# Reordering of vector, scalar and tensor engine work around the first head pair, the last attention head, the post-mixer norm and the final token scaling

A Trainium2 kernel in raw Bass, reviewed for correctness before it was run.

## The reference

~~~python
import jax, jax.numpy as jnp
from jax import lax
import numpy as np
D_MODEL = 2048
BATCH = 1
SEQ = 512
DEPTH = 1
CHUNK = 64
D_MIX = D_MODEL
N_ATTN_HEADS = 16
HEAD_DIM = 64
D_ATTN = N_ATTN_HEADS * HEAD_DIM
D_RNN = D_MIX - D_ATTN
N_RNN_BLOCKS = 16
RNN_BLOCK = D_RNN // N_RNN_BLOCKS
RNN_CONV_W = 4
RG_C = 8.0
D_FF = 3 * D_MODEL
FFN_CONV_W = 3
Q_BLOCK = 128
EPS = 1e-6
D_IN = 3 * D_ATTN + N_ATTN_HEADS + 2 * D_RNN
SPLITS = (D_ATTN, 2 * D_ATTN, 3 * D_ATTN, 3 * D_ATTN + N_ATTN_HEADS, 3 * D_ATTN + N_ATTN_HEADS + D_RNN)
kernel_name = "fox_rglru_hymba_sandwich_block"
def rmsnorm(x, g):
    xf = x.astype(jnp.float32)
    y = xf * lax.rsqrt(jnp.mean(xf * xf, axis=-1, keepdims=True) + EPS)
    return (y * g.astype(jnp.float32)).astype(x.dtype)
def causal_dwconv(x, w, b):
    K = w.shape[0]
    S = x.shape[1]
    xp = jnp.pad(x, ((0, 0), (K - 1, 0), (0, 0)))
    return sum(xp[:, k:k + S] * w[k] for k in range(K)) + b
def forgetting_attention(q, k, v, log_f):
    S = q.shape[1]
    c = jnp.cumsum(log_f, axis=1).transpose(0, 2, 1)
    scale = HEAD_DIM ** -0.5
    outs = []
    for i in range(S // Q_BLOCK):
        q0 = i * Q_BLOCK
        kv_len = q0 + Q_BLOCK
        qb = q[:, q0:kv_len].astype(jnp.float32)
        kb = k[:, :kv_len].astype(jnp.float32)
        vb = v[:, :kv_len].astype(jnp.float32)
        logits = (jnp.einsum('bqhd,bkhd->bhqk', qb, kb) * scale
                  + c[:, :, q0:kv_len, None] - c[:, :, None, :kv_len])
        qpos = q0 + jnp.arange(Q_BLOCK)
        kpos = jnp.arange(kv_len)
        logits = jnp.where(kpos[None, :] <= qpos[:, None], logits, -jnp.inf)
        p = jax.nn.softmax(logits, axis=-1)
        outs.append(jnp.einsum('bhqk,bkhd->bqhd', p, vb).astype(v.dtype))
    return jnp.concatenate(outs, axis=1)
def rg_lru(x, w_a, b_a, w_x, b_x, lam):
    B, S, _ = x.shape
    xf = x.astype(jnp.float32)
    xb = xf.reshape(B, S, N_RNN_BLOCKS, RNN_BLOCK)
    r = jax.nn.sigmoid(jnp.einsum('bsni,nij->bsnj', xb, w_a.astype(jnp.float32)).reshape(B, S, D_RNN) + b_a)
    i_g = jax.nn.sigmoid(jnp.einsum('bsni,nij->bsnj', xb, w_x.astype(jnp.float32)).reshape(B, S, D_RNN) + b_x)
    log_a = -RG_C * r * jax.nn.softplus(-lam.astype(jnp.float32))
    a = jnp.exp(log_a)
    mult = jnp.sqrt(-jnp.expm1(2.0 * log_a))
    mult = jnp.where(jnp.arange(S)[None, :, None] == 0, 1.0, mult)
    bterm = mult * i_g * xf
    def combine(left, right):
        a1, b1 = left
        a2, b2 = right
        return a1 * a2, a2 * b1 + b2
    _, h = lax.associative_scan(combine, (a, bterm), axis=1)
    return h.astype(x.dtype)
def hybrid_mixer(h, w_in, b_forget, conv_rnn_w, conv_rnn_b, w_rg_a, b_rg_a, w_rg_x, b_rg_x,
                 rg_lambda, norm_attn_out, norm_rnn_out, w_out):
    B, S, _ = h.shape
    proj = h @ w_in
    q, k, v, f_logit, x_rnn, g_rnn = jnp.split(proj, SPLITS, axis=-1)
    q = q.reshape(B, S, N_ATTN_HEADS, HEAD_DIM)
    k = k.reshape(B, S, N_ATTN_HEADS, HEAD_DIM)
    v = v.reshape(B, S, N_ATTN_HEADS, HEAD_DIM)
    log_f = jax.nn.log_sigmoid((f_logit + b_forget).astype(jnp.float32))
    y_attn = forgetting_attention(q, k, v, log_f).reshape(B, S, D_ATTN)
    x_rnn = causal_dwconv(x_rnn, conv_rnn_w, conv_rnn_b)
    y_rnn = rg_lru(x_rnn, w_rg_a, b_rg_a, w_rg_x, b_rg_x, rg_lambda) * jax.nn.gelu(g_rnn)
    y = jnp.concatenate([rmsnorm(y_attn, norm_attn_out), rmsnorm(y_rnn, norm_rnn_out)], axis=-1)
    return y @ w_out
def conv_gated_mlp(h, w_gate, w_up, conv_ffn_w, conv_ffn_b, w_down):
    g = causal_dwconv(h @ w_gate, conv_ffn_w, conv_ffn_b)
    return (jax.nn.gelu(g) * (h @ w_up)) @ w_down
def setup_inputs(seed: int = 0) -> dict:
    key = jax.random.key(seed)
    ks = jax.random.split(key, 24)
    f32 = jnp.float32
    nrm = lambda k, shape, s: jax.random.normal(k, shape, f32) * s
    gain = lambda k, shape: 1.0 + 0.02 * jax.random.normal(k, shape, f32)
    L = DEPTH
    u = jax.random.uniform(ks[10], (L, D_RNN), f32, 0.9, 0.999)
    a0 = u ** (1.0 / RG_C)
    rg_lambda = jnp.log(a0) - jnp.log1p(-a0)
    return {
        "x": jax.random.normal(ks[0], (BATCH, SEQ, D_MODEL), f32),
        "norm_mix_pre": gain(ks[1], (L, D_MODEL)),
        "w_in": nrm(ks[2], (L, D_MODEL, D_IN), D_MODEL ** -0.5),
        "b_forget": 2.0 + 0.5 * jax.random.normal(ks[3], (L, N_ATTN_HEADS), f32),
        "conv_rnn_w": nrm(ks[4], (L, RNN_CONV_W, D_RNN), RNN_CONV_W ** -0.5),
        "conv_rnn_b": nrm(ks[5], (L, D_RNN), 0.01),
        "w_rg_a": nrm(ks[6], (L, N_RNN_BLOCKS, RNN_BLOCK, RNN_BLOCK), RNN_BLOCK ** -0.5),
        "b_rg_a": nrm(ks[7], (L, D_RNN), 0.01),
        "w_rg_x": nrm(ks[8], (L, N_RNN_BLOCKS, RNN_BLOCK, RNN_BLOCK), RNN_BLOCK ** -0.5),
        "b_rg_x": nrm(ks[9], (L, D_RNN), 0.01),
        "rg_lambda": rg_lambda,
        "norm_attn_out": gain(ks[11], (L, D_ATTN)),
        "norm_rnn_out": gain(ks[12], (L, D_RNN)),
        "w_out": nrm(ks[13], (L, D_MIX, D_MODEL), D_MIX ** -0.5),
        "norm_mix_post": gain(ks[14], (L, D_MODEL)),
        "norm_ffn_pre": gain(ks[15], (L, D_MODEL)),
        "w_gate": nrm(ks[16], (L, D_MODEL, D_FF), D_MODEL ** -0.5),
        "w_up": nrm(ks[17], (L, D_MODEL, D_FF), D_MODEL ** -0.5),
        "conv_ffn_w": nrm(ks[18], (L, FFN_CONV_W, D_FF), FFN_CONV_W ** -0.5),
        "conv_ffn_b": nrm(ks[19], (L, D_FF), 0.01),
        "w_down": nrm(ks[20], (L, D_FF, D_MODEL), D_FF ** -0.5),
        "norm_ffn_post": gain(ks[21], (L, D_MODEL)),
    }
def reference(x, norm_mix_pre, w_in, b_forget, conv_rnn_w, conv_rnn_b, w_rg_a, b_rg_a, w_rg_x,
              b_rg_x, rg_lambda, norm_attn_out, norm_rnn_out, w_out, norm_mix_post, norm_ffn_pre,
              w_gate, w_up, conv_ffn_w, conv_ffn_b, w_down, norm_ffn_post):
    for l in range(DEPTH):
        h = rmsnorm(x, norm_mix_pre[l])
        y = hybrid_mixer(h, w_in[l], b_forget[l], conv_rnn_w[l], conv_rnn_b[l], w_rg_a[l], b_rg_a[l],
                         w_rg_x[l], b_rg_x[l], rg_lambda[l], norm_attn_out[l], norm_rnn_out[l], w_out[l])
        x = x + rmsnorm(y, norm_mix_post[l])
        h = rmsnorm(x, norm_ffn_pre[l])
        y = conv_gated_mlp(h, w_gate[l], w_up[l], conv_ffn_w[l], conv_ffn_b[l], w_down[l])
        x = x + rmsnorm(y, norm_ffn_post[l])
    return x
_drawn_inputs = setup_inputs
def setup_inputs(seed=0):
    import zlib
    import numpy as np
    out = dict(_drawn_inputs(seed))
    spreads = {}
    factors = {'b_rg_a': 26.838,
     'b_rg_x': 8.0,
     'norm_attn_out': 16.333,
     'norm_rnn_out': 17.232,
     'norm_mix_post': 3.389,
     'norm_ffn_pre': 3.309,
     'conv_ffn_b': 22.862,
     'norm_ffn_post': 16.402}
    for name, (base, spread) in spreads.items():
        noise = np.random.default_rng([zlib.crc32(name.encode()), seed]).standard_normal(out[name].shape)
        drawn = base * np.exp(spread * noise) if base else spread * noise
        out[name] = __import__('jax').numpy.asarray(drawn.astype(out[name].dtype))
    for name, factor in factors.items():
        out[name] = (out[name] * factor).astype(out[name].dtype)
    return out
~~~

## The kernel before

This version passed the check below.

Parts that the change does not touch are left out, as marked.

~~~python
from contextlib import ExitStack
import concourse.bass as bass
from concourse import mybir
F32 = mybir.dt.float32
F32R = mybir.dt.float32r
ALU = mybir.AluOpType
ACT = mybir.ActivationFunctionType
AXX = mybir.AxisListType.X
P = 128
S = 512
D = 2048
KT = D // P
DA = 1024
NP = DA // P
HD = 64
RG_C = 8.0
FF = 3 * D
FT = FF // P
QT = S // P
UK = 8
UW = UK * P
EPS = 1e-6
SCALE = HD ** -0.5
NEG = -1e30
PER_PAIR = 10
U_MIX = 2
U_OUT = U_MIX + PER_PAIR * NP
U_FF = U_OUT + 2 * KT
U_DOWN = U_FF + 4 * FT
PLAIN = 6
NS = FT - PLAIN
U_FAST = U_FF + 4 * PLAIN
U_HID = U_FAST + 7 * NS
HS = S // 2
GROUPS = 4
PER_GROUP = FT // 2
NU = U_DOWN + GROUPS * PER_GROUP
N_OUT, N_FF, N_FAST, N_HID = U_OUT - U_MIX, U_FF - U_MIX, U_FAST - U_MIX, U_HID - U_MIX
MORE_MIX = (32, 32)
MORE = (32, 64)
COLS = {}
# ... lines 42 to 47 left out
NPAR = _n
S_SEGS = [(3, 0, 0, 0), (2, 1, 0, 512), (0, 1, 384, 896), (1, 2, 0, 1024)]
S_COL = {q: c for q, _, _, c in S_SEGS}
T_SEGS = [(0, 0, 0, 0), (1, 1, 0, 512), (3, 1, 384, 896), (2, 2, 0, 1024)]
T_COL = {j: c for j, _, _, c in T_SEGS}
T_BANKS = [(0, 512), (512, 512), (1024, 256)]
CAUSAL = 1280
X_CHUNKS = ((0, 1), (1, 2), (2, 4), (4, 6), (6, 8), (8, 10), (10, 12), (12, 14), (14, KT))
Q_, K_, X_, G_, V_ = range(5)
OPENING = 4
PAIR_ORDER = tuple(2 * t + h for t in (X_, Q_, K_, V_, G_) for h in range(2))
FIRST_ORDER = (2 * X_ + 1, 2 * Q_ + 1, 2 * K_ + 1, 2 * V_ + 1, 2 * G_, 2 * G_ + 1)
OUT_OPEN = ((0, 1, 2, 3), (4, 5, 6, 8), (9, 10, 11, 12), (13, 14, 15, 7))
OUT_PARTS = (((0, 0, 4, 0),), ((0, 4, 7, 0), (1, 0, 1, 3)), ((1, 1, 5, 0),), ((1, 5, 8, 0), (0, 7, 8, 3)))
Y_ORDER = (0, 1, 2, 3, 4, 5, 6, 8, 9, 10, 11, 12, 13, 14, 7, 15)
AFTER_Y = 2 * KT
OPEN = 8
LINE = 64
# ... lines 66 to 85 left out
def block_kernel(nc, xT, par_d, weights, gate_w, out):
    negc_d = nc.dram_tensor("negc", [2 * NP, S], F32, kind="Internal").ap()
    h_d = nc.dram_tensor("h_spill", [FT, P, S], F32, kind="Internal").ap()
    with ExitStack() as ctx:
        def sb_in(stack, name, shape, dt=F32):
            return stack.enter_context(nc.sbuf_tensor(name, [P, *shape], dt))
        def sb(name, shape, dt=F32):
            return sb_in(ctx, name, shape, dt)
        def sem(name):
            return ctx.enter_context(nc.semaphore(name))
# ... lines 96 to 110 left out
        banks = [ctx.enter_context(nc.psum_tensor(f"bank{i}", [P, S], F32)) for i in range(8)]
        PJ, SB, PT = banks[0:2], banks[2:5], banks[5:8]
        HEAD_BANKS = (SB, PT)
        OUT_BANKS = ((SB[0], SB[1]), (SB[2], PJ[1]), (PJ[0], PT[0]), (PT[1], PT[2]))
        DOWN_BANKS = (banks[0:4], banks[4:8])
# ... lines 116 to 256 left out
        def by_head(bank):
            return bank[:].rearrange("p (j e d) -> p j e d", j=QT, e=2)
        def y_tile(i):
            return y_a[:, i] if i < 2 else y_b[:, i - 2]
        def h_half(t, s, kt=None):
            r = 4 * s if kt is None else 4 * s + 2 * kt
            return t[:, r:r + (4 if kt is None else 2), HS:S]
# ... lines 264 to 271 left out
        RAW_OF = (lambda i: raw[:, 0], lambda i: raw_s24[:], lambda i: raw_s1[:, i % 2], lambda i: raw_s3[:],
# ... lines 273 to 372 left out
        def _(pool):
            pool.dma_start(gw[:], gate_w[0]).then_inc(gw_landed, 16)
            pool.memset(eps[:], EPS)
            pool.memset(ones[:], 1.0).then_inc(consts_set, 1)
            pool.memset(ident[:], 0.0).then_inc(zeros_set, 1)
            pool.memset(mask[:], 0.0).then_inc(zeros_set, 1)
            pool.memset(xr[:, 0:4], 0.0).then_inc(zeros_set, 1)
            pool.memset(acc[:], 0.0).then_inc(zeros_set, 1)
            pool.memset(acc_b[:], 0.0).then_inc(zeros_set, 1)
            pool.memset(pick[:], 0.0).then_inc(zeros_set, 1)
# ... lines 383 to 388 left out
            pool.affine_select(out=mask[:], in_=mask[:], compare_op=ALU.is_ge, fill=NEG, base=0,
                               pattern=[[-1, P]], channel_multiplier=1).then_inc(consts_set, 1)
            pool.wait_ge(sum_done, 1)
            pool.memset(acc[:], 0.0).then_inc(sums_cleared, 1)
            pool.memset(acc_b[:], 0.0).then_inc(sums_cleared, 1)
            pool.wait_ge(negc_ready, 1)
# ... lines 395 to 446 left out
        def _(act):
# ... lines 448 to 451 left out
            def split_down(n, s):
                act.wait_ge(raw_landed[s], (n - s) * 8 + (N_FAST * 8 + 16 + MORE[s]))
                act.wait_ge(unit_used, n + (N_HID - 1))
                act.activation(wd_hi[s], raw[:, s], ACT.Copy).then_inc(hi_done, 1)
            def split_h(n, s, ku, first=False):
                if first:
                    act.wait_ge(h_landed[ku % 12], ku // 12 * 16 + 16)
# ... lines 459 to 461 left out
            def root(n, bank, dst, width=D):
                act.wait_ge(sum_done, n)
                act.activation(dst, bank[:], ACT.Sqrt, scale=1.0 / width, bias=eps[:, 0:1]).then_inc(std_done, 1)
            def column_roots(n, sums):
                act.wait_ge(sum_done, n)
                act.activation(cols[:, 0], sums[:, 0:QT], ACT.Sqrt, scale=1.0 / D, bias=eps[:, 0:1]).then_inc(
                    std_done, 1)
            def pt_his(n, e):
                for b, (c, w) in enumerate(T_BANKS):
                    act.wait_ge(pt_done, n * 3 + (b + 1))
                    act.activation(pt_hi[e][:, c:c + w], HEAD_BANKS[e][b][:, 0:w], ACT.Copy).then_inc(pt_hi_done, 1)
            def exps(n, i0, i1):
                for i, (qt, _, _, c) in list(enumerate(S_SEGS))[i0:i1]:
                    act.wait_ge(max_done, n * 4 + (i + 1))
# ... lines 476 to 504 left out
                    act.activation(y_low[:, e], bank[HD:], ACT.Copy).then_inc(ylo_done, 1)
            def attention_square(p):
                act.wait_ge(ya_taken, p * 2)
                act.activation(sq[:, 0], tile_of(y_t, p - 1), ACT.Square).then_inc(ysq_done, 1)
            def recurrent_square(p):
                act.wait_ge(yr_done, p)
                act.activation(sq[:, 1], tile_of(y_t, p + (NP - 1)), ACT.Square).then_inc(ysq_done, 1)
            def pair(p, first):
                u = p * PER_PAIR
                split(u + 1, 1, MORE_MIX)
                if first:
                    pt_his(p * 2 - 2, 0)
                    exps(p * 2 - 1, 0, 4)
                else:
                    exps(p * 2 - 1, 2, 4)
                split(u + 2, 0, MORE_MIX)
                gelu(p)
                split(u + 3, 1, MORE_MIX)
                pt_his(p * 2 - 1, 1)
                split(u + 4, 0, MORE_MIX)
                gate_weights(p)
                if first:
                    split(u + 5, 1, MORE_MIX)
                    high_of(q_hi, ev, q_taken, p, q_hi_done)
                    attention_low(p, PJ[0], PJ[1])
                    high_of(xc_hi, xc, xc_done, p, xc_hi_done)
                else:
                    high_of(xc_hi, xc, xc_done, p, xc_hi_done)
                    split(u + 5, 1, MORE_MIX)
                    high_of(q_hi, ev, q_taken, p, q_hi_done)
                    attention_low(p, PJ[0], PJ[1])
# ... lines 536 to 615 left out
            for e, bank in enumerate((PT[0], PT[2])):
                act.activation(negc[:, e], bank[:], ACT.Copy).then_inc(negc_copied, 1)
            exps(0, 0, 4)
            v_his(1)
            split(10, 0, MORE_MIX)
            act.wait_ge(lam_ready, 1)
            act.wait_ge(negc_stored, 16)
            gate_exponentials(1)
            gate_root(1)
            pair(1, True)
            with act.Fori(2, NP) as p:
                pair(p, False)
            def y_hi(k):
                act.activation(act_hi[:, k], y_t[:, k], ACT.Copy, scale=col("g_y", k)).then_inc(act_hi_done, 1)
            act.wait_ge(unit_used, N_OUT - 1)
            for k in range(7):
                y_hi(k)
            exps(2 * NP - 1, 2, 4)
            split(N_OUT + 1, 1, (32, 48))
            y_hi(8)
            gelu(NP)
            split(N_OUT + 2, 0)
            pt_his(2 * NP - 1, 1)
            for k in (9, 10, 11, 12, 13, 14):
                y_hi(k)
            split(N_OUT + 3, 1)
            attention_low(NP, PJ[0], PT[0])
            act.wait_ge(ya_taken, 2 * NP)
            y_hi(NP - 1)
            split(N_OUT + 4, 0)
            attention_square(NP)
            act.wait_ge(yr_done, NP)
            y_hi(KT - 1)
            recurrent_square(NP)
            split(N_OUT + 5, 1)
            split(N_OUT + 6, 0)
            root(2, PT[1], rms_a[:], DA)
            root(3, PT[2], rms_b[:], DA)
            def out_square(t):
                act.wait_ge(o_done, t + 1)
                act.activation(sq[:, 0], o1[:], ACT.Square).then_inc(osq_done, 1)
            split(N_OUT + 7, 1)
            split(N_OUT + 8, 0)
# ... lines 659 to 670 left out
            column_roots(4, SB[2])
            def x1_tile(k):
                act.wait_ge(x1_done, k + 1)
                act.activation(act_hi[:, k], x1[:, k], ACT.Copy, scale=col("g_ffn", k)).then_inc(act_hi_done, 1)
                act.activation(og[:, k], x1[:, k], ACT.Square).then_inc(x1sq_done, 1)
                act.dma_start(out[:, k], x1[:, k]).then_inc(x1_stored, 16)
            def gelu_gate(j):
# ... lines 678 to 685 left out
            def gain_x1(k):
                act.wait_ge(act_split, AFTER_Y + k + KT // 2 + 1)
                for n in (k, k + KT // 2):
                    ins = act.activation(x1[:, n], x1[:, n], ACT.Copy, scale=col("g_ffn", n))
                ins.then_inc(x1_gained, 1)
            def t_hi(k):
                act.wait_ge(t_formed, k + 1)
                act.activation(tsum[:, :, 0, k], sq[:].rearrange("p a (b n) -> p (a b) n", n=HS), ACT.Copy).then_inc(
                    t_hi_done, 1)
            def last_tap(j):
# ... lines 696 to 784 left out
            split_h(1, 1, 1, True)
            def both(n, s, ku, first=False):
                split_down(n, s)
                split_h(n, s, ku, first)
# ... lines 789 to 819 left out
            def scale_last(i):
                act.wait_ge(y_r_done, i + 1)
                act.activation(y_tile(i)[:, 3 * S:], DOWN_BANKS[1][i][:], ACT.Copy, scale=y_r[:, i:i + 1]).then_inc(
                    y_scaled_a, 1)
            def token_root(i):
# ... lines 825 to 838 left out
        def _(dve):
# ... lines 840 to 855 left out
            def invert_root(n, dst, src, inverted):
                dve.wait_ge(std_done, n)
                dve.reciprocal(dst, src).then_inc(rms_set, 1)
                dve.wait_ge(rms_set, inverted)
            def invert_columns():
                dve.wait_ge(std_done, 4)
                chain(dve.reciprocal(cols[:, 1], cols[:, 0]))
                shape = [P, QT, P]
# ... lines 864 to 877 left out
            def lambda_terms():
# ... lines 879 to 884 left out
                dve.tensor_scalar(lam4[:], lt[:, 4], RG_C / 2, None, ALU.mult)
                dve.tensor_scalar(lam8[:], lt[:, 4], -RG_C, None, ALU.mult).then_inc(lam_ready, 1)
            H = 2 * NP
            def forget_logits():
# ... lines 889 to 899 left out
            def forget_logs():
# ... lines 901 to 904 left out
                dve.scalar_tensor_tensor(out=f_x, in0=f_p, scalar=-2.0, in1=f_x, op0=ALU.mult,
                                         op1=ALU.add).then_inc(f_logs, 1)
            def forget_sums():
                dve.wait_ge(f_back, 1)
                dve.tensor_tensor_scan(tt[0:H], st[0:H], PT[1][0:H], 0.0, ALU.mult, ALU.subtract).then_inc(
                    negc_ready, 1)
            def pt_los(n, e):
                for b, (c, w) in enumerate(T_BANKS):
                    dve.wait_ge(pt_hi_done, n * 3 + (b + 1))
                    dve.tensor_tensor(pt_lo[e][:, c:c + w], HEAD_BANKS[e][b][:, 0:w], word(pt_hi[e][:, c:c + w]),
                                      ALU.subtract).then_inc(pt_split, 1)
            def logits(n, e, p, i0, i1):
                if e:
                    dve.wait_ge(pt_done, n * 3)
# ... lines 919 to 923 left out
                for i, (qt, b, bc, c) in list(enumerate(S_SEGS))[i0:i1]:
# ... lines 925 to 930 left out
                    else:
                        ins.then_inc(s_taken, 1)
                        dve.wait_ge(s_taken, n * 3 + (b + 1))
                    diag = sm[:, c + w - P:c + w]
                    chain(dve.tensor_tensor(diag, diag, mask[:], ALU.add))
                    dve.tensor_reduce(stats[:, 0, i:i + 1], sm[:, c:c + w], AXX, ALU.max, negate=True).then_inc(
                        max_done, 1)
            def probabilities(n):
                dve.wait_ge(exp_done, n * 4 + 4)
                chain(dve.reciprocal(stats[:, 2], stats[:, 1]))
                for i, (qt, _, _, c) in enumerate(S_SEGS):
                    seg = sm[:, c:c + P * (qt + 1)]
                    ins = dve.tensor_scalar(seg, seg, stats[:, 2, i:i + 1], None, ALU.mult)
                ins.then_inc(probs_ready, 1)
            def v_out(p):
                bank = SB[2] if isinstance(p, int) and p == 0 else PJ[1]
# ... lines 947 to 969 left out
            def recurrent_out(p):
                dve.wait_ge(gel_done, p)
                dve.tensor_tensor(tile_of(y_t, p + (NP - 1)), w2[:], gel[:], ALU.mult).then_inc(yr_done, 1)
            def attention_out(p, a, b):
                for e, bank in enumerate((a, b)):
                    dve.wait_ge(ylo_done, p * 2 - 1 + e)
                    h = slice(HD * e, HD * e + HD)
                    dve.tensor_tensor(tile_of(y_t, p - 1, h), bank[0:HD], y_low[:, e], ALU.add).then_inc(ya_taken, 1)
            def add_squares(p, last=False):
                for e, a in enumerate((acc, acc_b)):
                    dve.wait_ge(ysq_done, p * 2 - 1 + e)
                    ins = dve.tensor_tensor(a[:], a[:], sq[:, e], ALU.add)
                    ins.then_inc(ynorm_ready, 1) if last else chain(ins)
            def x_out(p):
                dve.wait_ge(unit_used, 5 if isinstance(p, int) and p == 0 else p * PER_PAIR + 2)
                dve.tensor_tensor(xr[:, 4:], PJ[1][:], rms[:], ALU.mult).then_inc(x_taken, 1)
            def convolution(p):
# ... lines 987 to 989 left out
                for tap in (2, 1, 0):
                    ins = dve.scalar_tensor_tensor(out=xc[:], in0=xr[:, 1 + tap:1 + tap + S],
                                                   scalar=col("conv_w", p + tap * NP), in1=xc[:], op0=ALU.mult,
                                                   op1=ALU.add)
                    chain(ins) if tap else ins.then_inc(xc_done, 1)
            def low_of(dst, src, hi, hi_sem, p, done):
                dve.wait_ge(hi_sem, p + 1)
                dve.tensor_tensor(dst[:], src[:], word(hi[:]), ALU.subtract).then_inc(done, 1)
            def q_out(p):
                dve.wait_ge(unit_used, 6 if isinstance(p, int) and p == 0 else p * PER_PAIR + 4)
                dve.tensor_tensor(ev[:], SB[0][:], rms[:], ALU.mult).then_inc(q_taken, 1)
            def k_out(p):
                dve.wait_ge(unit_used, 7 if isinstance(p, int) and p == 0 else p * PER_PAIR + 6)
                dve.wait_ge(q_split, p + 1)
                dve.tensor_tensor(ev[:], SB[1][:], rms[:], ALU.mult).then_inc(k_taken, 1)
            def g_out(p):
                dve.wait_ge(unit_used, p * PER_PAIR)
                dve.wait_ge(k_split, p)
                dve.tensor_tensor(ev[:], PJ[0][:], rms[:], ALU.mult).then_inc(g_taken, 1)
            def pair(p, first):
                u = p * PER_PAIR
                split(u + 1, 1)
                if first:
                    pt_los(p * 2 - 2, 0)
                    logits(p * 2 - 1, 1, p - 1, 0, 4)
                else:
                    logits(p * 2 - 1, 1, p - 1, 2, 4)
                split(u + 2, 0)
                probabilities(p * 2 - 1)
                g_out(p)
                if not first:
                    decay(p)
                split(u + 3, 1)
                x_out(p)
                pt_los(p * 2 - 1, 1)
                if first:
                    decay(p)
                    split(u + 4, 0)
                    recurrence(p)
                    split(u + 5, 1)
                else:
                    recurrence(p)
                    split(u + 4, 0)
                recurrent_out(p)
                if first:
                    q_out(p)
                    low_of(q_lo, ev, q_hi, q_hi_done, p, q_split)
                    attention_out(p, PJ[0], PJ[1])
                convolution(p)
                low_of(gw_lo, gw, gw_hi, gw_hi_done, p, gw_split)
                low_of(xc_lo, xc, xc_hi, xc_hi_done, p, xc_split)
                if not first:
                    split(u + 5, 1)
                    q_out(p)
                    low_of(q_lo, ev, q_hi, q_hi_done, p, q_split)
                    attention_out(p, PJ[0], PJ[1])
                add_squares(p)
                split(u + 6, 0)
                k_out(p)
                low_of(k_lo, ev, k_hi, k_hi_done, p, k_split)
                split(u + 7, 1)
                logits(p * 2, 0, p, 0, 4)
                probabilities(p * 2)
                split(u + 8, 0)
# ... lines 1054 to 1105 left out
            invert_root(1, rms[:], std, 1)
            forget_logits()
            x_out(0)
            convolution(0)
            split(7, 1)
            forget_negabs()
            low_of(xc_lo, xc, xc_hi, xc_hi_done, 0, xc_split)
            q_out(0)
            forget_logs()
            low_of(q_lo, ev, q_hi, q_hi_done, 0, q_split)
            split(8, 0)
            k_out(0)
            low_of(k_lo, ev, k_hi, k_hi_done, 0, k_split)
            forget_sums()
            v_out(0)
            split(9, 1)
            logits(0, 0, 0, 0, 4)
            probabilities(0)
            v_los(1)
            split(10, 0)
            dve.wait_ge(sums_cleared, 2)
            pair(1, True)
            with dve.Fori(2, NP) as p:
                chain.loop(p - 2, 10 + 2 + 5 + 5 + 3 + 2)
                pair(p, False)
                chain.end_loop(NP - 2)
            def y_lo(k):
                dve.wait_ge(act_hi_done, KT + Y_ORDER.index(k) + 1)
                dve.scalar_tensor_tensor(out=act_lo[:, k], in0=y_t[:, k], scalar=col("g_y", k), in1=word(act_hi[:, k]),
                                         op0=ALU.mult, op1=ALU.subtract).then_inc(act_split, 1)
            for k in (0, 1, 2, 3):
                y_lo(k)
            logits(2 * NP - 1, 1, NP - 1, 2, 4)
            split(N_OUT + 1, 1)
            y_lo(4)
            probabilities(2 * NP - 1)
            y_lo(5)
            y_lo(6)
            g_out(NP)
            y_lo(8)
            split(N_OUT + 2, 0)
            pt_los(2 * NP - 1, 1)
            for k in (9, 10, 11, 12, 13, 14):
                y_lo(k)
            split(N_OUT + 3, 1)
            decay(NP)
            attention_out(NP, PJ[0], PT[0])
            y_lo(NP - 1)
            split(N_OUT + 4, 0)
            recurrence(NP)
            recurrent_out(NP)
            y_lo(KT - 1)
            add_squares(NP, True)
            split(N_OUT + 5, 1)
            split(N_OUT + 6, 0)
# ... lines 1161 to 1164 left out
            def out_tile(t, s, after_taken=None):
                first, second = OUT_BANKS[s]
                last = isinstance(t, int) and t == KT - 1
                if isinstance(t, int) and t == 0:
                    dve.wait_ge(unit_used, N_OUT + 4)
                else:
                    dve.wait_ge(unit_used, t * 2 + (N_OUT + 1 if last else N_OUT + 2))
                chain(dve.tensor_tensor(o1[:], first[:], rms_a[:], ALU.mult))
                if last:
                    dve.wait_ge(unit_used, t * 2 + (N_OUT + 2))
                dve.tensor_tensor(o2[:], second[:], rms_b[:], ALU.mult).then_inc(wo_taken, 1)
                if after_taken:
                    after_taken()
                dve.wait_ge(wo_taken, t + 1)
                dve.tensor_tensor(o1[:], o1[:], o2[:], ALU.add).then_inc(o_done, 1)
                dve.wait_ge(o_done, t + 1)
                dve.tensor_scalar(tile_of(og, t), o1[:], col("g_post", t), None, ALU.mult)
                dve.wait_ge(osq_done, t + 1)
                ins = dve.tensor_tensor(acc[:], acc[:], sq[:, 0], ALU.add)
                ins.then_inc(osum_ready, 1) if last else chain(ins)
            out_tile(0, 0, lambda: split(N_OUT + 8, 0))
            out_tile(1, 1)
            split(N_OUT + 9, 1)
            out_tile(2, 2)
            split(N_OUT + 10, 0)
            out_tile(3, 3)
            with dve.Fori(1, 3) as i:
                chain.loop(i - 1, 8)
                for m in range(4):
                    split(i * 8 + (N_OUT + 2 * m + 3), 1)
                    out_tile(i * 4 + m, m)
                    split(i * 8 + (N_OUT + 2 * m + 4), 0)
                chain.end_loop(2)
            for t in range(KT - 4, KT - 1):
                split(N_OUT + 2 * t + 3, 1)
                out_tile(t, t % 4)
                split(N_OUT + 2 * t + 4, 0)
            out_tile(KT - 1, 3)
            split(N_FF + 1, 1)
            invert_columns()
            dve.wait_ge(res_landed, 16 * KT)
            def x1_tile(k):
                dve.tensor_tensor(og[:, k], og[:, k], PT[2][:], ALU.mult).then_inc(og_scaled, 1)
                dve.wait_ge(og_scaled, k + 1)
                dve.tensor_tensor(x1[:, k], x1[:, k], og[:, k], ALU.add).then_inc(x1_done, 1)
            def x1_lo(k):
                dve.wait_ge(x1_done, k + 1)
                lo_of_scaled(k, x1, "g_ffn", 2 * KT + k)
            dve.wait_ge(spread_done, 1)
            for k in range(KT):
                x1_tile(k)
                if k:
                    x1_lo(k - 1)
                if k >= 4 and k % 2 == 0:
                    split(N_FF + k // 2, k // 2 % 2)
            x1_lo(KT - 1)
            def gate_in(j, bank, used):
                dve.wait_ge(unit_used, used)
                dve.tensor_tensor(gb[:, 2:], bank[:], rms[:], ALU.mult).then_inc(gate_taken, 1)
            def taps(j):
                dve.wait_ge(tap_done, j + 1)
                chain(dve.scalar_tensor_tensor(out=cv[:], in0=gb[:, 1:1 + S], scalar=col("ffn_w", j + FT), in1=cv[:],
                                               op0=ALU.mult, op1=ALU.add))
                dve.scalar_tensor_tensor(out=cv[:], in0=gb[:, 0:S], scalar=col("ffn_w", j), in1=cv[:],
                                         op0=ALU.mult, op1=ALU.add).then_inc(conv_done, 1)
# ... lines 1230 to 1237 left out
            def add_x1_squares(k0, k1):
                for k in range(k0, k1):
                    dve.wait_ge(x1sq_done, k + 1)
                    ins = dve.tensor_tensor(acc[:], og[:, 0] if k == 1 else acc[:], og[:, k], ALU.add)
                    chain(ins) if k < KT - 1 else ins.then_inc(x1sum_ready, 1)
            split(N_FF + 8, 0)
            add_x1_squares(1, 6)
# ... lines 1245 to 1268 left out
            invert_root(5, rms[:], std, 4)
            dve.wait_ge(sum_done, 6)
            dve.tensor_scalar(eps_y[:], PT[2][:, 0:QT], EPS / D, EPS * EPS, ALU.mult, ALU.add).then_inc(eps_y_done, 1)
            chain(dve.memset(gb[:, 0:2], 0.0))
# ... lines 1273 to 1390 left out
            def down_tile(g, i):
                if not i:
                    dve.wait_ge(unit_used, N_HID + (g + 1) * PER_GROUP)
                dve.tensor_copy(y_tile(i)[:, S * g:S * g + S], DOWN_BANKS[g % 2][i][:]).then_inc(wd_taken, 1)
            for g in range(GROUPS):
                n = g * PER_GROUP
# ... lines 1397 to 1412 left out
            dve.wait_ge(wd_taken, QT * (GROUPS - 1))
            dve.wait_ge(eps_y_done, 1)
            dve.wait_ge(wdsq_done, QT * (GROUPS - 1))
            dve.tensor_tensor(y_p[:, 0], y_sq[:, 0], y_sq[:, 1], ALU.add).then_inc(y_summed, 1)
            dve.tensor_tensor(y_p[:, 1], y_sq[:, 2], eps_y[:], ALU.add).then_inc(y_summed, 1)
            dve.wait_ge(y_summed, 2)
            dve.tensor_tensor(y_p[:, 0], y_p[:, 0], y_p[:, 1], ALU.add).then_inc(y_summed, 1)
            dve.wait_ge(y_summed, 3)
            for i in range(QT):
                dve.wait_ge(y_std_done, i + 2)
                dve.reciprocal(y_r[:, i:i + 1], y_s[:, i:i + 1]).then_inc(y_r_done, 1)
                dve.wait_ge(y_r_done, i + 1)
                dve.tensor_scalar(y_tile(i)[:, 0:3 * S], y_tile(i)[:, 0:3 * S], y_r[:, i:i + 1], None,
                                  ALU.mult).then_inc(y_scaled_d, 1)
            dve.wait_ge(x1_back_landed, 16)
            for k in range(KT):
                dve.wait_ge(lifted, k + 1)
                dve.scalar_tensor_tensor(out=x1_b[:, k], in0=banks[k % 8][:], scalar=col("g_ffn_post", k),
                                         in1=x1_b[:, k], op0=ALU.mult, op1=ALU.add).then_inc(taken, 1)
        @block.tensor
        def _(pe):
            def product(dst, a, b, start, stop, goes_on=False):
                (ah, al), (bh, bl) = a, b
                pe.matmul(dst, ah, bh, start=start, stop=False, skip_group_check=goes_on)
                pe.matmul(dst, ah, bl, start=False, stop=False, skip_group_check=goes_on)
                return pe.matmul(dst, al, bh, start=False, stop=stop, skip_group_check=goes_on)
            def w_tile(s, c):
                return w_hi[s][:, c * P:c * P + P], w_lo[s][:, c * P:c * P + P]
            def unit(u, s, half, bank, start, stop, each=None, middle=None):
                pe.wait_ge(split_done, u + 1)
                for i in range(UK):
# ... lines 1444 to 1450 left out
                last.then_inc(unit_used, 1)
            def tile(u, bank, between=None, middle=None, middle2=None):
                unit(u, 0, 0, bank, True, False, middle=middle)
                if between:
                    between()
                unit(u + 1, 1, 1, bank, False, True, middle=middle2)
            def channel_sum(bank, *srcs):
                for i, src in enumerate(srcs):
                    last = pe.matmul(bank[:], ones[:], src, start=(i == 0), stop=(i == len(srcs) - 1))
                last.then_inc(sum_done, 1)
            def column_sum(bank, src):
                for j in range(QT):
                    last = pe.matmul(bank[:, j:j + 1], src[:, P * j:P * j + P], ones[:, 0:1], start=True, stop=True)
                last.then_inc(sum_done, 1)
            def spread(bank):
                pe.wait_ge(diag_done, 1)
                pe.matmul(bank[:], ones[:], sq[:, 0], start=True, stop=True).then_inc(spread_done, 1)
            def score_parts(e, qt, b, bc):
                h = slice(HD * e, HD * e + HD)
# ... lines 1470 to 1516 left out
            def pair_scores(p):
# ... lines 1518 to 1520 left out
                scores((0, 1))
            def pair(p, first):
                u = p * PER_PAIR
                pe.wait_ge(v_split, p)
# ... lines 1525 to 1546 left out
            def after_split(n):
                return lambda k: pe.wait_ge(act_split, n + k + 1)
            def keep_busy(n, bank):
                for _ in range(n):
                    pe.matmul(bank[:, 0:P], ones[:], ones[:], start=True, stop=True)
# ... lines 1552 to 1574 left out
            def forget_back():
                pe.wait_ge(f_logs, 1)
                for j in range(QT):
                    last = pe.transpose(PT[1][0:2 * NP, P * j:P * j + P], f_x[:, 2 * NP * j:2 * NP * j + 2 * NP], ident[:])
                last.then_inc(f_back, 1)
            def first_scores():
                pe.wait_ge(q_split, 1)
                pe.wait_ge(k_split, 1)
                pe.wait_ge(v_taken, 1)
                pe.wait_ge(negc_copied, 2)
                scores((0, 1))
            pe.wait_ge(consts_set, 1)
            keep_busy(20, PT[2])
            pe.wait_ge(consts_set, 5)
            for m in range(OPENING):
                opening_unit(m)
            unit(4, 0, 1, PJ[1], False, True, after_split(0))
            pe.wait_ge(wf_split, 1)
            forget(0, UK)
            pe.wait_ge(sq_added, KT)
            channel_sum(PT[2], acc[:], acc_b[:])
            forget(UK, KT).then_inc(f_done, 1)
            unit(5, 1, 1, SB[0], False, True)
            forget_lift()
            unit(6, 0, 1, SB[1], False, True)
            pe.wait_ge(std_done, 1)
            gates(0, PT[0], PT[2])
            unit(7, 1, 1, SB[2], False, True, middle=forget_back)
# ... lines 1603 to 1613 left out
            def y_split(k):
                pe.wait_ge(act_split, KT + Y_ORDER.index(k) + 1)
            def out_half(t, s, half, middle=None):
                u = t * 2 + (N_OUT + half)
                unit(u, half, half, OUT_BANKS[s][half], True, True, middle=middle)
# ... lines 1619 to 1650 left out
                last = product(PJ[0][:], w_tile(0, k), (act_hi[:, k], act_lo[:, k]), k == 0, k == UK - 1)
            last.then_inc(unit_used, 1)
            out_half(2, 2, 1, sums_of_y)
            pe.wait_ge(std_done, 3)
            out_half(3, 3, 0)
            out_half(3, 3, 1)
            with pe.Fori(1, KT // 4) as i:
                for m in range(4):
                    pe.wait_ge(wo_taken, i * 4 + (m - 3))
                    out_half(i * 4 + m, m, 0)
                    out_half(i * 4 + m, m, 1)
            pe.wait_ge(wo_taken, KT - 1)
            keep_busy(22, PJ[0])
            pe.wait_ge(osum_ready, 1)
            pe.wait_ge(std_done, 3)
            column_sum(SB[2], acc)
            keep_busy(14, PJ[0])
            spread(PT[2])
            keep_busy(14, PJ[0])
            pe.wait_ge(wo_taken, KT)
            for m in range(OPEN):
                pe.wait_ge(split_done, N_FF + m + 1)
                for kt in range(2):
                    k = 2 * m + kt
                    pe.wait_ge(act_split, AFTER_Y + k + 1)
                    for i, bank in enumerate((SB[0], SB[1], PT[0], PT[1])):
                        last = product(bank[:], w_tile(m % 2, 2 * i + kt), (act_hi[:, k], act_lo[:, k]),
                                       k == 0, k == KT - 1)
                last.then_inc(unit_used, 1)
            def x1_sum():
                pe.wait_ge(x1sum_ready, 1)
                channel_sum(SB[2], acc[:])
                column_sum(PT[2], acc)
            tile(N_FF + 8, PJ[0])
            tile(N_FF + 10, PJ[1], between=x1_sum)
            pe.wait_ge(eps_y_done, 1)
            tile(N_FF + 12, PT[2])
            pe.wait_ge(std_done, 5)
            tile(N_FF + 14, SB[2])
            pe.wait_ge(gate_taken, 3)
# ... lines 1691 to 1710 left out
            for i in range(NS):
# ... lines 1712 to 1735 left out
                fast_product(i, 6, b, t_sum(3), False)
            def down_unit(n, s, out_banks, start=False, stop=False):
                pe.wait_ge(split_done, n + (N_HID + 1))
                pe.wait_ge(h_split, n + 1)
# ... lines 1740 to 1754 left out
            for g in range(GROUPS):
# ... lines 1756 to 1766 left out
                if g < GROUPS - 1:
                    down_unit(n + PER_GROUP - 1, 1, out_banks, stop=True)
                else:
                    last_unit(n + PER_GROUP - 1, 1, out_banks)
            def lift(k, i):
                return pe.transpose(banks[k % 8][:, P * i:P * i + P], y_tile(i)[:, P * k:P * k + P], ident[:])
            for i in range(QT - 1):
                pe.wait_ge(y_scaled_d, i + 1)
                for k in range(4):
                    lift(k, i)
            pe.wait_ge(y_scaled_d, QT)
            for k in range(4):
                lift(k, QT - 1).then_inc(lifted, 1)
            pe.wait_ge(y_scaled_a, QT)
            for k in range(4, KT):
                at_least(pe, taken, k - 7)
                for i in range(QT):
                    last = lift(k, i)
                last.then_inc(lifted, 1)
def kernel(x, norm_mix_pre, w_in, b_forget, conv_rnn_w, conv_rnn_b, w_rg_a, b_rg_a, w_rg_x, b_rg_x, rg_lambda,
           norm_attn_out, norm_rnn_out, w_out, norm_mix_post, norm_ffn_pre, w_gate, w_up, conv_ffn_w, conv_ffn_b,
           w_down, norm_ffn_post):
    import numpy as np
    import concourse.bacc as bacc
    from concourse.bass_utils import run_bass_kernel_spmd
    def tiles(v):
# ... lines 1793 to 1826 left out
    aps = [nc.dram_tensor(n, a.shape, F32, kind="ExternalInput").ap() for n, a in arrays.items()]
    out = nc.dram_tensor("out", (P, KT, S), F32, kind="ExternalOutput").ap()
# ... lines 1829 to 1833 left out
~~~

## The change

The change shortens waits at the seams of the kernel. Weight splits are issued earlier among the softmax steps, `forget_sums` and the convolution of the first pair start sooner, and the last head's GELU moves behind ready `y` tiles. In the post-mixer norm, TensorE sums the squares of the first 15 output tiles from `acc` while the last tile is still being formed, then adds the last tile's squares directly from `sq`, so VectorE skips one addition. The last token block is scaled in two pieces so that the first transposes can start earlier.

~~~diff
--- before.py
+++ after.py
@@ -513,12 +513,14 @@
                 u = p * PER_PAIR
                 split(u + 1, 1, MORE_MIX)
                 if first:
                     pt_his(p * 2 - 2, 0)
-                    exps(p * 2 - 1, 0, 4)
-                else:
+                    exps(p * 2 - 1, 0, 2)
+                    split(u + 2, 0, MORE_MIX)
                     exps(p * 2 - 1, 2, 4)
-                split(u + 2, 0, MORE_MIX)
+                else:
+                    exps(p * 2 - 1, 2, 4)
+                    split(u + 2, 0, MORE_MIX)
                 gelu(p)
                 split(u + 3, 1, MORE_MIX)
                 pt_his(p * 2 - 1, 1)
                 split(u + 4, 0, MORE_MIX)
@@ -629,15 +631,17 @@
                 act.activation(act_hi[:, k], y_t[:, k], ACT.Copy, scale=col("g_y", k)).then_inc(act_hi_done, 1)
             act.wait_ge(unit_used, N_OUT - 1)
             for k in range(7):
                 y_hi(k)
+            split(N_OUT + 1, 1, (32, 48))
             exps(2 * NP - 1, 2, 4)
-            split(N_OUT + 1, 1, (32, 48))
             y_hi(8)
+            split(N_OUT + 2, 0)
+            for k in (9, 10, 11):
+                y_hi(k)
             gelu(NP)
-            split(N_OUT + 2, 0)
             pt_his(2 * NP - 1, 1)
-            for k in (9, 10, 11, 12, 13, 14):
+            for k in (12, 13, 14):
                 y_hi(k)
             split(N_OUT + 3, 1)
             attention_low(NP, PJ[0], PT[0])
             act.wait_ge(ya_taken, 2 * NP)
@@ -1010,12 +1014,14 @@
                 u = p * PER_PAIR
                 split(u + 1, 1)
                 if first:
                     pt_los(p * 2 - 2, 0)
-                    logits(p * 2 - 1, 1, p - 1, 0, 4)
+                    logits(p * 2 - 1, 1, p - 1, 0, 3)
+                    split(u + 2, 0)
+                    logits(p * 2 - 1, 1, p - 1, 3, 4)
                 else:
                     logits(p * 2 - 1, 1, p - 1, 2, 4)
-                split(u + 2, 0)
+                    split(u + 2, 0)
                 probabilities(p * 2 - 1)
                 g_out(p)
                 if not first:
                     decay(p)
@@ -1033,13 +1039,14 @@
                 recurrent_out(p)
                 if first:
                     q_out(p)
                     low_of(q_lo, ev, q_hi, q_hi_done, p, q_split)
-                    attention_out(p, PJ[0], PJ[1])
                 convolution(p)
                 low_of(gw_lo, gw, gw_hi, gw_hi_done, p, gw_split)
                 low_of(xc_lo, xc, xc_hi, xc_hi_done, p, xc_split)
-                if not first:
+                if first:
+                    attention_out(p, PJ[0], PJ[1])
+                else:
                     split(u + 5, 1)
                     q_out(p)
                     low_of(q_lo, ev, q_hi, q_hi_done, p, q_split)
                     attention_out(p, PJ[0], PJ[1])
@@ -1114,10 +1121,10 @@
             forget_logs()
             low_of(q_lo, ev, q_hi, q_hi_done, 0, q_split)
             split(8, 0)
             k_out(0)
+            forget_sums()
             low_of(k_lo, ev, k_hi, k_hi_done, 0, k_split)
-            forget_sums()
             v_out(0)
             split(9, 1)
             logits(0, 0, 0, 0, 4)
             probabilities(0)
@@ -1143,10 +1150,12 @@
             y_lo(6)
             g_out(NP)
             y_lo(8)
             split(N_OUT + 2, 0)
+            for k in (9, 10, 11):
+                y_lo(k)
             pt_los(2 * NP - 1, 1)
-            for k in (9, 10, 11, 12, 13, 14):
+            for k in (12, 13, 14):
                 y_lo(k)
             split(N_OUT + 3, 1)
             decay(NP)
             attention_out(NP, PJ[0], PT[0])
@@ -1178,11 +1187,17 @@
                 dve.wait_ge(wo_taken, t + 1)
                 dve.tensor_tensor(o1[:], o1[:], o2[:], ALU.add).then_inc(o_done, 1)
                 dve.wait_ge(o_done, t + 1)
                 dve.tensor_scalar(tile_of(og, t), o1[:], col("g_post", t), None, ALU.mult)
+                if last:
+                    return
                 dve.wait_ge(osq_done, t + 1)
                 ins = dve.tensor_tensor(acc[:], acc[:], sq[:, 0], ALU.add)
-                ins.then_inc(osum_ready, 1) if last else chain(ins)
+                if isinstance(t, int) and t == KT - 2:
+                    ins.then_inc(osum_ready, 1)
+                    dve.wait_ge(osum_ready, 1)
+                else:
+                    chain(ins)
             out_tile(0, 0, lambda: split(N_OUT + 8, 0))
             out_tile(1, 1)
             split(N_OUT + 9, 1)
             out_tile(2, 2)
@@ -1202,20 +1217,26 @@
             out_tile(KT - 1, 3)
             split(N_FF + 1, 1)
             invert_columns()
             dve.wait_ge(res_landed, 16 * KT)
+            def scale_og(k):
+                dve.tensor_tensor(og[:, k], og[:, k], PT[2][:], ALU.mult).then_inc(og_scaled, 1)
             def x1_tile(k):
-                dve.tensor_tensor(og[:, k], og[:, k], PT[2][:], ALU.mult).then_inc(og_scaled, 1)
                 dve.wait_ge(og_scaled, k + 1)
                 dve.tensor_tensor(x1[:, k], x1[:, k], og[:, k], ALU.add).then_inc(x1_done, 1)
             def x1_lo(k):
                 dve.wait_ge(x1_done, k + 1)
                 lo_of_scaled(k, x1, "g_ffn", 2 * KT + k)
             dve.wait_ge(spread_done, 1)
-            for k in range(KT):
+            scale_og(0)
+            x1_tile(0)
+            scale_og(1)
+            x1_lo(0)
+            x1_tile(1)
+            for k in range(2, KT):
+                scale_og(k)
                 x1_tile(k)
-                if k:
-                    x1_lo(k - 1)
+                x1_lo(k - 1)
                 if k >= 4 and k % 2 == 0:
                     split(N_FF + k // 2, k // 2 % 2)
             x1_lo(KT - 1)
             def gate_in(j, bank, used):
@@ -1421,10 +1442,11 @@
             for i in range(QT):
                 dve.wait_ge(y_std_done, i + 2)
                 dve.reciprocal(y_r[:, i:i + 1], y_s[:, i:i + 1]).then_inc(y_r_done, 1)
                 dve.wait_ge(y_r_done, i + 1)
-                dve.tensor_scalar(y_tile(i)[:, 0:3 * S], y_tile(i)[:, 0:3 * S], y_r[:, i:i + 1], None,
-                                  ALU.mult).then_inc(y_scaled_d, 1)
+                for c0, c1 in ((0, 3 * S),) if i < QT - 1 else ((0, S), (S, 3 * S)):
+                    dve.tensor_scalar(y_tile(i)[:, c0:c1], y_tile(i)[:, c0:c1], y_r[:, i:i + 1], None,
+                                      ALU.mult).then_inc(y_scaled_d, 1)
             dve.wait_ge(x1_back_landed, 16)
             for k in range(KT):
                 dve.wait_ge(lifted, k + 1)
                 dve.scalar_tensor_tensor(out=x1_b[:, k], in0=banks[k % 8][:], scalar=col("g_ffn_post", k),
@@ -1583,9 +1605,9 @@
                 pe.wait_ge(v_taken, 1)
                 pe.wait_ge(negc_copied, 2)
                 scores((0, 1))
             pe.wait_ge(consts_set, 1)
-            keep_busy(20, PT[2])
+            keep_busy(18, PT[2])
             pe.wait_ge(consts_set, 5)
             for m in range(OPENING):
                 opening_unit(m)
             unit(4, 0, 1, PJ[1], False, True, after_split(0))
@@ -1659,15 +1681,21 @@
                     pe.wait_ge(wo_taken, i * 4 + (m - 3))
                     out_half(i * 4 + m, m, 0)
                     out_half(i * 4 + m, m, 1)
             pe.wait_ge(wo_taken, KT - 1)
-            keep_busy(22, PJ[0])
             pe.wait_ge(osum_ready, 1)
-            pe.wait_ge(std_done, 3)
-            column_sum(SB[2], acc)
-            keep_busy(14, PJ[0])
+            for j in range(QT):
+                pe.matmul(SB[2][:, j:j + 1], acc[:, P * j:P * j + P], ones[:, 0:1], start=j == 0, stop=False,
+                          skip_group_check=True)
+            keep_busy(10, PJ[0])
+            pe.wait_ge(osq_done, KT)
+            for j in range(QT):
+                last = pe.matmul(SB[2][:, j:j + 1], sq[:, 0, P * j:P * j + P], ones[:, 0:1], start=False, stop=j == QT - 1,
+                                 skip_group_check=True)
+            last.then_inc(sum_done, 1)
+            keep_busy(5, PJ[0])
             spread(PT[2])
-            keep_busy(14, PJ[0])
+            keep_busy(12, PJ[0])
             pe.wait_ge(wo_taken, KT)
             for m in range(OPEN):
                 pe.wait_ge(split_done, N_FF + m + 1)
                 for kt in range(2):
@@ -1776,8 +1804,9 @@
                     lift(k, i)
             pe.wait_ge(y_scaled_d, QT)
             for k in range(4):
                 lift(k, QT - 1).then_inc(lifted, 1)
+            pe.wait_ge(y_scaled_d, QT + 1)
             pe.wait_ge(y_scaled_a, QT)
             for k in range(4, KT):
                 at_least(pe, taken, k - 7)
                 for i in range(QT):
~~~

## The check

The check is the build for the chip, then a run in the instruction-level simulator with its race detector on. The run must end, and the outputs must be finite and agree with the reference within bounds. The ways it can end:

A. it passes
B. a data race: two accesses to the same memory (SBUF, PSUM or DRAM) that nothing orders, a PSUM bank conflict among them
C. a semaphore race: a wait that different increments can meet, or an increment or clear that is not ordered with a wait and can change what the wait sees
D. deadlock or hang: instructions wait on each other for ever, whether the build finds the cycle, the simulator stops, or the run times out
E. NaN or inf turns up in an output or on the way
F. wrong values: finite, but they differ from the reference by more than the check allows
G. a read of memory that was never written or still holds another tile's data, or an access out of bounds
H. the build refuses the kernel: no space, an operand or instruction that the hardware rules do not allow, or a check of the builder such as low-precision accumulation
I. the chip stops the program with an error

## The review, before the run

**Post-mixer column sum (most new logic).**
- Bank `SB[2]` last held out tile 13 (slot 1). `pe.wait_ge(wo_taken, KT - 1)` means tiles 0 to 14 are evacuated, so `SB[2]` is free, and so is `PJ[0]` (tile 14) for `keep_busy`. Tile 15 lives in `PT[1]`/`PT[2]`.
- `spread(PT[2])` precedes `wo_taken, KT`. It waits for `diag_done`, which VectorE raises after `out_tile(KT - 1, 3)`, so `PT[2]` has been read.
- `acc`: its last add is now t = 14, a Python int in `range(KT - 4, KT - 1)`, so `osum_ready` is raised exactly once. PE waits for it before reading. The next `acc` write is in `add_x1_squares`, behind `std_done` 4, hence behind `sum_done` 4.
- `sq[:, 0]`: the t = 14 add reads it. ScalarE overwrites it for t = 15 only after `o_done` 16, which VectorE reaches after `dve.wait_ge(osum_ready, 1)`. PE reads it after `osq_done` 16. The diagonal overwrites it only after `std_done` 4, which follows those reads.
- VectorE no longer waits for `osq_done` 16, but `std_done` 4 covers that transitively.
- Written bits: only j = 0 of the first pass starts, clearing the bank. Columns 1 to 3 then overwrite clear bits, and the second pass adds on set bits. This is the one-`first_mm`, disjoint-columns idiom the Trainium skill's PSUM page allows. `keep_busy` starts only in `PJ[0]`.
- `sum_done` still rises once here, to 4. The dropped `std_done, 3` wait is redundant, because PE already waits for it before `out_half(3, 3, 0)`.
- The untracked `og[:, 15]` write is ordered before `scale_og(15)` by the later chained reciprocal.
- Chain counts: the loop keeps 2 × 4 = 8 per trip. Only static calls changed.

**First pair.**
- `logits(…, 0, 3)` yields three maxima and `exps(…, 0, 2)` needs two. Both engines then do `split(u + 2, 0)`, then the rest.
- The split needs unit u, an X unit. Its consumer `x_out` reads `PJ[1]`, so it should not depend on the fourth logit segment. Segment 3 is alone in bank 2, so cutting at 3 splits no bank.
- `attention_out` now follows `low_of(xc_lo…)`. ScalarE does `attention_low` before `high_of(xc_hi…)`, and `attention_low` waits for no `ya_taken` of this pair. `convolution` already precedes, so there is no cycle. The looped pair already uses this VectorE order.

**`forget_sums` before `low_of(k_lo…)`.** It needs `f_back`, raised in the middle of unit 7. Unit 7 needs split 7 and `f_logs`, both earlier on VectorE, and does not wait for `k_split`. The scan's output and `ev` are separate. The producer of `st` is not shown; the only ordering removed is the `k_hi_done` wait.

**Last head.**
- ScalarE's order of `y_hi` is still 0–6, 8, 9–14, 7, 15, matching `Y_ORDER`.
- `y_hi(8)` still follows `split(N_OUT + 1…)`, which should carry the wait on unit 79, the last reader of the old upper half.
- `split(N_OUT + 1)` before `exps` matches the loop body.
- `gelu(NP)` waits for `g_out(NP)`. VectorE needs only `y_hi(0–6)`, the splits and `exps` before that, all ahead of `gelu` on ScalarE. `pt_los` follows `pt_his` on both sides.

**x1 tiles.** `og_scaled` is 1 before `x1_tile(0)` and 2 before `x1_tile(1)`. `x1_lo` runs in order 0 to 15, so `act_split` keeps its meaning.

**Final scaling.** `y_scaled_d` now reaches 5. At 4, columns 0:512 of block 3 are ready, exactly what k = 0 to 3 need. `QT + 1` guards the rest, and `y_scaled_a` still guards banks 4–7.

**Numerics and shapes.** It is the same sum in a different order. The slices of `sq` are 128 × 128, like those of `acc`.

**Least trust:** the two-pass accumulation in `SB[2]`, where columns 0 to 2 never carry `stop`. `skip_group_check=True` and the final stop should satisfy the checker.

Chances: A 86%, B 4%, C 1%, D 4%, E 0.5%, F 2%, G 1%, H 1%, I 0.5%.

Forecast: A.

## The result

The version passed the check. It also gave the right result on a Trainium2 chip.

## An earlier try

An earlier version of this change failed with a data race:

~~~text
RaceCondition: Single-core race (core 0)
WRITE(o1) without proper synchronization with prior op READ(o1) which is DVE instruction #830, but this WRITE is only synchronized with DVE instructions through #829.
Prior Instruction I-4844 : DVE TensorScalarPtr wait:S[o_done]>=15 out=[dt.float32@og_set+7168:[[8192, 128], [1, 512]]] in=[dt.float32@o1_set:[[512, 128], [1, 512]], dt.float32@par_set+110:[[337, 128], [1, 1]]] op0=AluOpType.mult reverse0=False op1=AluOpType.bypass reverse1=False apply_transpose=False is_tensor_scalar_addr=False is_scalar_tensor_tensor=False is_tensor_tensor_scan=False negate_second_output=False 
Current Instruction I-4850 : DVE TensorTensor wait:S[unit_used]>=111 out=[dt.float32@o1_set:[[512, 128], [1, 512]]] in=[dt.float32@bank6_set:[[512, 128], [1, 512]], dt.float32@rms_a_set:[[512, 128], [1, 512]]] op=AluOpType.mult  update:S[dve_chain]++1
~~~

From that version to this one:

~~~diff
--- before.py
+++ after.py
@@ -1186,19 +1186,23 @@
                     after_taken()
                 dve.wait_ge(wo_taken, t + 1)
                 dve.tensor_tensor(o1[:], o1[:], o2[:], ALU.add).then_inc(o_done, 1)
                 dve.wait_ge(o_done, t + 1)
                 dve.tensor_scalar(tile_of(og, t), o1[:], col("g_post", t), None, ALU.mult)
                 if last:
                     return
                 dve.wait_ge(osq_done, t + 1)
                 ins = dve.tensor_tensor(acc[:], acc[:], sq[:, 0], ALU.add)
-                ins.then_inc(osum_ready, 1) if isinstance(t, int) and t == KT - 2 else chain(ins)
+                if isinstance(t, int) and t == KT - 2:
+                    ins.then_inc(osum_ready, 1)
+                    dve.wait_ge(osum_ready, 1)
+                else:
+                    chain(ins)
             out_tile(0, 0, lambda: split(N_OUT + 8, 0))
             out_tile(1, 1)
             split(N_OUT + 9, 1)
             out_tile(2, 2)
             split(N_OUT + 10, 0)
             out_tile(3, 3)
             with dve.Fori(1, 3) as i:
                 chain.loop(i - 1, 8)
                 for m in range(4):
~~~

## Which parts matter

Each of these was run through the same check:

- the change without its part at lines 1214 to 1426 (from `for k in range(KT):`) of the kernel before: deadlocked ("DeadlockException: Deadlock detected! / simulate(): machine quiescent with 44 timeline(s) still parked — deadlock: /   core 0 I-1810: parked on SemWait { wait: SyncWait { sync_type: semaphore, id: 175, ant_name: Some("x1_done"), wait_mode: sem_ge_imm, wait_value: Some(1), wait_reg: None }, receive_overhead_ns: 8 }")
- the change without its part at lines 1587 to 1780 (from `keep_busy(20, PT[2])`) of the kernel before: failed with a data race ("RaceCondition: Single-core race (core 0) / READ(y_b) without proper synchronization with prior op WRITE(y_b) which is DVE instruction #2006, but this READ is only synchronized with DVE instructions through #2005. / Prior Instruction I-7400 : DVE TensorScalarPtr out=[dt.float32@y_b_set+2560:[[4096, 128], [1, 1024]]] in=[dt.float32@y_b_set+2560:[[4096, 128], [1, 1024]], dt.float32@y_r_set+3:[[4, 128], [1, 1]]] op0=AluOpType.mult reverse0=False op1=AluOpType.bypass reverse1=False apply_transpose=False is_tensor_scalar_addr=False is_scalar_tensor_tensor=Fals")

## Why

**`o1`, tiles 14 and 15.** The earlier try settles this place. In `out_tile`, the reader `dve.tensor_scalar(tile_of(og, t), o1[:], ...)` carries no increment, so a later one on VectorE must cover it. Before the change, the `acc` add of tile 14 did this through `chain(ins)`.

The new design needs that add to raise `osum_ready`, and the earlier try put the increment in place of the chain. The race message names that pair. The prior read writes `og_set+7168`, which is 14 × 512, so it belongs to tile 14. The later write waits for `unit_used` 111; with `N_OUT` = 80, `t * 2 + (N_OUT + 1)` is 111 for tile 15.

The present version adds `dve.wait_ge(osum_ready, 1)`. The add follows the `tensor_scalar` on VectorE, so waiting for it covers the read of `o1`.

**`SB[2]`, two passes.** `start=j == 0` clears the bank's written-bits once. Columns 1 to 3 then overwrite, and the second pass, with `start=False`, adds to all four columns. Had each column of the first pass started, the start of column 3 would have cleared the bits of columns 0 to 2. The second pass would then have replaced their sums with tile 15's squares alone: finite, wrong values. Not run.

**`acc` and `sq[:, 0]` on TensorE.** `pe.wait_ge(osum_ready, 1)` orders the first pass after the add of tile 14. `pe.wait_ge(osq_done, KT)` orders the second after ScalarE's sixteenth square. Dropping the second wait would leave the read of `sq` unordered with that write. Not run.

**Final scaling.** Block 3 now raises `y_scaled_d` twice. At `QT` the count vouches only for columns 0:512 of that block, which is what k = 0 to 3 read. `pe.wait_ge(y_scaled_d, QT + 1)` guards columns 512:1536.

The run without the TensorE part fails here. The unordered write is at `y_b_set+2560` with 1024 elements, which is 2048 + 512: block 3's second piece. That run also restored the old column sum, which would leave out tile 15's squares, but the race stopped it first.

**`og_scaled`.** `x1_tile(k)` no longer scales `og`; `scale_og(k)` does. The run that kept the old loop never called `scale_og`. On VectorE, `x1_tile(0)` meets `dve.wait_ge(og_scaled, k + 1)` before its own increment of `x1_done`. Nothing raises `og_scaled`, so a wait for `x1_done` 1 stays parked, as the message says.

In the full version `scale_og(0)` and `scale_og(1)` precede their `x1_tile` calls, and each loop trip scales first. That run also left out the two-piece scaling, so TensorE's wait for 5 could not have been met either; the run did not show it.

**Not settled.** The reorderings in the first pair, in the last head and around `forget_sums` have no run of their own. Only the pass of the whole covers them. The left-out lines of `split`, `gelu`, `attention_low` and the diagonal's writer were not seen.

## On a chip

This version also gave the right result on a Trainium2 chip, so the values are not left open for that run. A simulator pass alone would leave open whether the chip's written-bits act as assumed. The Trainium skill's PSUM page describes them as one per quadrant and column, and the two-pass sum in `SB[2]` uses 128 partitions and disjoint columns, so it fits that rule. Whether the new `keep_busy` counts are good for speed is shown by nothing here.

## The review in hindsight

The forecast was right. The decisive steps were closing `acc`, `sq` and `SB[2]` by named waits, and the statement that `QT + 1` guards the rest of block 3. The run without the TensorE part bears the last one out.

There is a real gap. The review cites `dve.wait_ge(osum_ready, 1)` only for `sq[:, 0]` and never lists `o1`. That wait is what separates tile 14's `tensor_scalar` from tile 15's first write of `o1`, and the earlier try failed without it. The printed code shows this: the `tensor_scalar` carries no increment, and the add of tile 14 lost its `chain`. The line on chain counts, "the loop keeps 2 × 4 = 8 per trip. Only static calls changed", checked the number and not what the removed link had ordered.

The place given least trust, the two-pass sum, held.

## What to carry to other kernels

When an increment on a chained instruction is redirected to another semaphore, list that instruction and every earlier one on that engine that the old chain covered, and see that a wait or an explicit drain covers each before a buffer it reads is written again or a buffer it writes is used. When one producer is cut into pieces, give each piece an increment and raise the consumer's wait to the count that covers what it reads. When a helper is split in two, check that every caller calls both halves. When a PSUM sum is split into passes over one bank, let only the first matmul issued in each bank and quadrant clear the bits, and keep the columns of different sums disjoint.
